# Two-layer transformer forward pass with sparse attention and gated feed-forward

A Trainium2 kernel in raw Bass, and a series of changes to it. Each change is traced through the code, then its result is given.

SP streams weight chunks through a four-slot ring `w_raw`; ACT rounds each chunk into `w_hi`, DVE writes the remainder into `w_lo`, and PE multiplies group after group into the `acc` banks. Activations are transposed on PE into the four `T` banks and split the same way, ACT's `high` first and DVE's `low` after it. Semaphores order the hand-overs, among them `split_full`, `split_hi` and `split_lo` for the activation blocks, `w_loaded`, `w_split_hi`, `w_split_lo` and `w_used` for the weights. A table `at`, indexed by chunk number, tells each engine which attention, pooling, normalisation or gating step to run between chunks. Before the first group PE transposes blocks 0 to 3 of the input, and the steps of chunks 0 and 1 transpose blocks 4 to 7.

## The inputs

The reference program's inputs, by name, type and shape:

~~~text
x: float32 [1, 256, 2048]
attn_norm_g: float32 [2048]
w_in: float32 [2048, 5200]
pool_w: float32 [4, 256, 256]
pool_scale: float32 [1024]
q_norm_g: float32 [128]
k_norm_g: float32 [128]
w_out: float32 [2048, 2048]
ffn_norm_g: float32 [2048]
w_up: float32 [2048, 11264]
conv_w: float32 [3, 11264]
conv_b: float32 [11264]
w_down: float32 [5632, 2048]
positions_2: int32 [1, 256]
attn_norm_2: float32 [1, 2048]
w_in_2: float32 [1, 2048, 8000]
q_norm_2: float32 [1, 512]
w_uq_2: float32 [1, 512, 1536]
kv_norm_2: float32 [1, 256]
w_ukv_2: float32 [1, 256, 2048]
w_branch_a_2: float32 [1, 1024, 2048]
w_branch_b_2: float32 [1, 1024, 2048]
w_out_2: float32 [1, 2048, 2048]
ffn_norm_2: float32 [1, 2048]
w_gate_2: float32 [1, 2048, 5632]
w_up_2: float32 [1, 2048, 5632]
w_down_2: float32 [1, 5632, 2048]
final_norm_2: float32 [2048]
~~~

## The kernel

This version passes the check below. Parts that the changes do not touch are left out, as marked.

~~~python
import concourse.bass as bass
from concourse import mybir
from contextlib import ExitStack
import math
import numpy as np
F32 = mybir.dt.float32
F32R = mybir.dt.float32r
I32 = mybir.dt.int32
ALU = mybir.AluOpType
ACT = mybir.ActivationFunctionType
AX = mybir.AxisListType
P = 128
S = 256
NT = S // P
D = 2048
KT = D // P
CW = 512
KC = 2
RING = 4
LEAD = 3
DFF = 5632
FT = DFF // P
PAIRS = DFF // CW
HD = 128
NH = 8
TOPK = 64
IDX_HEADS, IDX_DIM = 16, 64
WINDOWS = (2, 4, 8, 16)
ROPE_A, ROPE_B = 32, 64
EPS = 1e-6
FMIN = -3.4028234663852886e38
ROPE_THETA = 500000.0
ROUND = 1.5 * 2.0 ** 23
TWO_PI = (6.28125, 1.93500518798828125e-3, 3.019915981956753e-07)
BIG = 3.3e38
KEYS = P + S
G_ATTN1, G_FFN1, G_ATTN2, G_FFN2, G_POOL, G_CQ, G_CKV, G_Q, G_K = 0, 16, 32, 48, 64, 72, 76, 78, 79
G_ROWS = 80
CONV_COL = G_ROWS
CT = 2 * DFF // P
def rel_unit(u):
    return (0, 8 * u, 8, P) if u < 2 else (1, 4 * (u - 2), 4, S)
def plan():
    groups, first, at = [], [], {}
    def group(*g):
        first.append(first[-1] + len(groups[-1][3]) if groups else 0)
        groups.append(g)
        return first[-1] + len(g[3])
    def put(n, *step):
        at.setdefault(n, []).append(step)
    whole = list(range(KT // KC))
    def copy_out(n, kind, *dest):
        put(n, "evac", kind, len(groups) - 1, *dest)
        if kind == "stage" and dest[0] in ("q1", "k1"):
            put(n + 1, "headsq", dest[0], len(groups) - 1)
            put(n + 3, "headscale", dest[0], len(groups) - 1)
            put(n + 4, "turn_copy", dest[0], len(groups) - 1)
            put(n + 5, "copy2", *dest)
        elif kind == "stage" and dest[0] in ("qa", "ka"):
            put(n + 1, "rope", "a", len(groups) - 1)
            put(n + 4, "turn_copy", dest[0], len(groups) - 1)
            put(n + 5, "copy2", *dest)
        elif kind == "stage" and dest[0] == "qr":
            put(n + 1, "rope", "b", len(groups) - 1)
            put(n + 4, "turn_copy", dest[0], len(groups) - 1)
            put(n + 5, "copy2", *dest)
        elif kind == "stage":
            put(n + 1, "turn_copy", dest[0], len(groups) - 1)
            put(n + 2, "copy2", *dest)
    def attend(a, which, pair):
        put(a, "scores", which, pair)
        put(a + 1, "mask", which)
        put(a + 2, "exp", which)
        put(a + 3, "norm", which)
        put(a + 4, "turn_p", which)
        put(a + 5, "copy_p", which)
        put(a + 6, "pv", which, pair)
        put(a + 7, "split_y", which, pair)
# ... lines 79 to 91 left out
    put(4, "rstd0")
    put(5, "turn_taps"); put(6, "copy_taps")
    for n in range(2):
        b = group("w_in", 4096 + CW * n, CW, whole, "x")
        copy_out(b, "stage", "qi", n)
        if n == 0:
            b = group("w_in", 5120, 80, whole, "x")
            put(b, "evac_kw", len(groups) - 1); put(b + 1, "turn_ki", len(groups) - 1); put(b + 2, "copy_ki")
    for u in range(6):
        put(27 + 2 * u, "rel", u); put(28 + 2 * u, "relu", u); put(28 + 2 * u, "isc", u)
    for half in range(2):
        for name, col in (("q1", 1024), ("k1", 2048), ("v1", 3072)):
            b = group("w_in", col + CW * half, CW, whole, "x")
            copy_out(b, "v" if name == "v1" else "stage", name, half)
            if name == "q1" and half == 0:
                for r, n in enumerate((7, 8, 10, 12, 13, 14, 15, 16)):
                    put(b + n, "topk", r)
                put(b + 17, "select")
    attend(50, "one", 0); attend(58, "one", 1)
    attend(70, "one", 2); attend(78, "one", 3)
    for n in range(2):
        b = group("w_in", CW * n, CW, whole, "x")
        put(b, "evac", "stage", len(groups) - 1)
        put(b + 1, "pool_d", n, len(groups) - 1); put(b + 2, "copy_d", n)
        put(b + 3, "pool_y", n); put(b + 4, "split_pool", n)
    for n in range(4):
        b = group("w_out", CW * n, CW, [0, 1, 4, 5, 6, 7, 2, 3] if n == 0 else whole, "y")
        residual(n, len(groups) - 1, b, G_FFN1)
    up1 = b
    for j in range(PAIRS):
        group("w_up", CW * j, CW, whole, "x")
        b = group("w_up", DFF + CW * j, CW, whole, "x")
    put(b + 30, "angles")
# ... lines 125 to 146 left out
    gates = [(0, 0), (1, 0), (0, 1), (1, 1), (0, 2), (1, 2), (0, 3), (1, 3)]
    for k, (ab, n) in enumerate(gates):
        if k < 4:
            b = group("w_ukv_2", CW * k, CW, [0], "ckv")
# ... lines 151 to 174 left out
    def __init__(self):
        self.now, self.i, self.per = 0, None, 0
    def value(self, more=0):
        return self.now + more + (self.i * self.per if self.per else 0)
    def sixteens(self):
        return 16 * self.now + (self.i * (16 * self.per) if self.per else 0)
    def turns(self, ring, more=0):
        assert self.per % ring == 0
        return (self.now + more) // ring + (self.i * (self.per // ring) if self.per else 0)
def two_layer_kernel(nc, a, out):
# ... lines 185 to 187 left out
    G_IN2 = [g[0] for g in groups].index("w_in_2")
    gate_groups = [g for g, v in enumerate(groups) if v[0] == "w_in_2" and v[1] >= 3904]
    ctx = ExitStack()
    with ctx:
        def sb(name, shape, dt=F32, c=ctx):
            return c.enter_context(nc.sbuf_tensor(name, shape, dt))
        def sem(name):
            return ctx.enter_context(nc.semaphore(name))
# ... lines 196 to 251 left out
        with ExitStack() as r:
            f_hi, f_lo = sb("f_hi", [P, FT, S], F32R, r), sb("f_lo", [P, FT, S], F32R, r)
        rows = stage[:, 0].rearrange("p a b -> p (a b)")
        junk = half_b.rearrange("p a b -> p (a b)")
        pbuf = half_a.rearrange("p a b -> p (a b)")[:, 0:2 * KEYS]
# ... lines 257 to 259 left out
        acc = [[ctx.enter_context(nc.psum_tensor(f"acc{g}{t}", [P, CW], F32)) for t in range(NT)] for g in range(2)]
        T = [ctx.enter_context(nc.psum_tensor(f"bank{b}", [P, CW], F32)) for b in range(4)]
        w_loaded = [sem(f"w_loaded{i}") for i in range(RING)]
        w_split_hi, w_split_lo, w_used = sem("w_split_hi"), sem("w_split_lo"), sem("w_used")
        acc_taken = [sem("acc_taken0"), sem("acc_taken1")]
        x_loaded = [sem(f"x_loaded{n}") for n in range(4)]
        const_loaded, ident_loaded, rows_loaded, taps_loaded, pool_loaded = (sem(n) for n in (
            "const_loaded", "ident_loaded", "rows_loaded", "taps_loaded", "pool_loaded"))
        fgain_loaded, stored = sem("fgain_loaded"), sem("stored")
        cols_turned, cols_ready, taps_turned, taps_ready = (sem(n) for n in ("cols_turned", "cols_ready", "taps_turned", "taps_ready"))
        gqk_ready, premultiplied, angles, tables = sem("gqk_ready"), sem("premultiplied"), sem("angles"), sem("tables")
        consts_set, squared, mean_ready, rstd_ready = sem("consts_set"), sem("squared"), sem("mean_ready"), sem("rstd_ready")
        split_full, split_hi, split_lo = sem("split_full"), sem("split_hi"), sem("split_lo")
        copy_full, copy_done = sem("copy_full"), sem("copy_done")
        heads_mean, heads_rstd, heads_scaled, roped = sem("heads_mean"), sem("heads_rstd"), sem("heads_scaled"), sem("roped")
# ... lines 275 to 304 left out
        def _(sp):
            chunk, loads = Count(), [Count() for _ in range(RING)]
            def load_x(n):
                sp.dma_start(x[:, :, n * CW:(n + 1) * CW],
                             a["x"][0].rearrange("(t p) d -> p t d", p=P)[:, :, n * CW:(n + 1) * CW]).then_inc(x_loaded[n], 16)
            def load(name, col, width, c):
                if chunk.now >= RING:
                    sp.wait_ge(w_split_lo, chunk.value(1 - RING))
                slot = chunk.now % RING
                views = weight_view(name, col, width, c)
                for k, v in enumerate(views):
                    if len(views) > 1:
                        d = w_raw[:, slot, k, 0:width]
                        d = d.rearrange("p (h e) -> p h e", h=v.shape[1])
                    else:
                        d = w_raw[:, slot, :, 0:width]
                    sp.dma_start(d, v).then_inc(w_loaded[slot], 16)
                chunk.now += 1
            def pair(j, wa, ca, wb, cb):
                for w, c0 in ((wa, ca), (wb, cb)):
                    for c in range(KT // KC):
                        load(w, j * CW + c0, CW, c)
            sp.dma_start(ident[:], a["c_ident"]).then_inc(ident_loaded, 16)
            sp.dma_start(rows[0:G_ROWS, 0:P], a["gains"]).then_inc(rows_loaded, 16)
            g = 0
            while g < len(groups):
                if g == G_UP1:
                    with_loop(sp, {"chunk": chunk}, lambda j: pair(j, "w_up", 0, "w_up", DFF), {"chunk": 16})
                    g += 2 * PAIRS
                elif g == G_UP2:
                    with_loop(sp, {"chunk": chunk}, lambda j: pair(j, "w_gate_2", 0, "w_up_2", 0), {"chunk": 16})
                    g += 2 * PAIRS
                else:
                    name, col, width, ks, _ = groups[g]
                    for c in ks:
                        if chunk.now < 4:
                            load_x(chunk.now)
                        load(name, col, width, c)
                        if name == "w_down_2" and col == 0 and c == 16:
                            sp.dma_start(fgain, a["final_norm_2"].rearrange("(a n) -> a n", a=1).to_broadcast([P, D]))\
                              .then_inc(fgain_loaded, 16)
                    g += 1
            for t in range(NT):
                for h in range(2):
                    if t == 1 and h == 1:
                        sp.wait_ge(normalised_act, 1)
                    else:
                        sp.wait_ge(normalised, 2 * t + h + 1)
                    sp.dma_start(out[0, t * P:(t + 1) * P, h * 1024:(h + 1) * 1024],
                                 x[:, t, h * 1024:(h + 1) * 1024]).then_inc(stored, 16)
            sp.wait_ge(stored, 16 * 2 * NT)
        @block.gpsimd
        def _(pool):
            pool.wait_ge(w_split_lo, 8)
            pool.dma_start(causal[:], a["c_causal"]).then_inc(const_loaded, 16)
            pool.dma_start(pool_m[:], a["c_pool"]).then_inc(const_loaded, 16)
            pool.dma_start(cos[:, 0, :], a["c_freq"]).then_inc(const_loaded, 16)
            pool.dma_start(pos_i[:], a["positions_2"][0, :].rearrange("(t p) -> p t", p=P),
                           allow_slow_non_contiguous=True).then_inc(const_loaded, 16)
            n_rstd, n_heads, n_roped, n_lat, steps = [0], [0], [0], [0], [0]
            def step(ins):
                steps[0] += 1
                ins.then_inc(pool_step, 1)
            def power(n):
                pool.wait_ge(mean_ready, n + 1)
                pool.tensor_tensor(rstd[:], meansq[:], minus_half[:, 0:NT], ALU.pow).then_inc(rstd_ready, 1)
            pool.wait_ge(consts_set, 1)
            def on_heads(kind, g):
                n_heads[0] += 1
                pool.wait_ge(heads_mean, n_heads[0])
                pool.tensor_tensor(hrstd[:].rearrange("p a b -> p (a b)"), hmean[:].rearrange("p a b -> p (a b)"),
                                   minus_half[:], ALU.pow).then_inc(heads_rstd, 1)
            def on_rstd():
                power(n_rstd[0])
                n_rstd[0] += 1
            def on_lat(kind):
                k = ("cq", "ckv").index(kind)
                n_lat[0] += 1
                pool.wait_ge(lat_mean, n_lat[0])
                pool.tensor_tensor(lrstd[:, k], lmean[:, k], minus_half[:, 0:NT], ALU.pow).then_inc(lat_rstd, 1)
# ... lines 385 to 430 left out
        def _(pe):
            chunk, group, splits, copies = Count(), Count(), Count(), Count()
            rels, atts, convs, pvs, lats = Count(), Count(), Count(), [0], []
            roped_n, scaled_n = [0], [0]
            free = {}
            def wait_bank(*banks):
                for b in banks:
                    if b in free:
                        pe.wait_ge(*free[b])
            def turn(bank, pos, src, part=P):
                return pe.transpose(T[bank][:, pos:pos + part], src, ident[0:part, 0:part])
# ... lines 442 to 465 left out
            def stream(g, width, ks, kind, need=None, steps=None, table=True):
                if g is None or g >= 2:
                    pe.wait_ge(acc_taken[group.now % 2], 2 * group.turns(2))
                for c, kc in enumerate(ks):
                    if need and c in need:
                        pe.wait_ge(*need[c])
                    pe.wait_ge(w_split_lo, chunk.value(1))
                    for k in range(KC):
                        last = columns(c, k, width, stationary(kind, kc * KC + k),
# ... lines 475 to 489 left out
            def turn_ki(g):
# ... lines 491 to 495 left out
                free[0] = (copy_done, copies.now)
            def four(bank, pick, done, n):
                for cc in range(2):
                    for t in range(NT):
                        last = turn(bank, cc * S + t * P, pick(cc, t))
                last.then_inc(done, 1)
# ... lines 502 to 563 left out
            def on_pv(which, pair):
                wait_bank(2)
                pe.wait_ge(copy_done, pvs[0])
                for j in range(2):
                    v = operands(which, pair, j)[2]
                    pe.matmul(T[2][:, j * S:(j + 1) * S], v[:, 0], pT[:, j * S:(j + 1) * S], start=True, stop=False)
                    last = pe.matmul(T[2][:, j * S + P:(j + 1) * S], v[:, 1], pT[:, 2 * S + j * P:2 * S + (j + 1) * P],
                                     start=False, stop=True)
                last.then_inc(split_full, 1)
                splits.now += 1
                free[2] = (split_lo, splits.now)
            def on_pool_d(n, g):
                pe.wait_ge(const_loaded, 16 * 4)
                wait_bank(0, 1)
                pe.wait_ge(acc_taken[g % 2], 2 * (g // 2 + 1))
                for cc in range(4):
                    o, w = T[cc // 2][:, (cc % 2) * S:(cc % 2 + 1) * S], 2 * n + cc // 2
                    st = stage[:, g % 2, :, cc * P:(cc + 1) * P]
                    pe.matmul(o, st[:, 0], pool_m[:, w, 0:S], start=True, stop=False)
                    last = pe.matmul(o[:, P:S], st[:, 1], pool_m[:, w, S:KEYS], start=False, stop=True)
                    if cc % 2:
                        last.then_inc(copy_full, 1)
                        copies.now += 1
                        free[cc // 2] = (copy_done, copies.now)
            def on_pool_y(n):
                wait_bank(2, 3)
                pe.wait_ge(copy_done, copies.now)
                pe.wait_ge(pool_loaded, 16)
                for w in range(2):
                    for dc in range(2):
                        o = T[2 + w][:, dc * S:(dc + 1) * S]
                        for cc in range(2):
                            last = pe.matmul(o, pool_w[:, 2 * n + w, cc, dc * P:(dc + 1) * P], dT[:, 2 * w + cc],
                                             start=cc == 0, stop=cc == 1)
                    last.then_inc(split_full, 1)
                    splits.now += 1
                    free[2 + w] = (split_lo, splits.now)
            def on_turn_x(n, g):
                pe.wait_ge(acc_taken[g % 2], 2 * (g // 2 + 1))
                for b in range(2):
                    wait_bank(b)
                    four(b, lambda cc, t: x[:, t, n * CW + (2 * b + cc) * P:n * CW + (2 * b + cc + 1) * P], split_full, 1)
                    splits.now += 1
                    free[b] = (split_lo, splits.now)
            def on_turn_stage(g, banks, wait):
                pe.wait_ge(*wait)
                for b in banks:
                    wait_bank(b)
                    four(b, lambda cc, t: stage[:, g % 2, t, (2 * b + cc) * P:(2 * b + cc + 1) * P], split_full, 1)
                    splits.now += 1
                    free[b] = (split_lo, splits.now)
            def on_turn_lat(kind, g):
                on_turn_stage(g, range(2 if kind == "cq" else 1), (acc_taken[g % 2], 2 * (g // 2 + 1)))
                lats.append(splits.now)
            def on_turn_mix(g):
                mix_n[0] += 1
                on_turn_stage(0, range(2), (mixed, mix_n[0]))
            def on_turn_kr():
# ... lines 622 to 626 left out
                copies.now += 1
                free[0] = (copy_done, copies.now)
            def on_turn_kn(k, g):
                wait_bank(0)
                pe.wait_ge(acc_taken[g % 2], 2 * (g // 2 + 1))
                four(0, lambda cc, t: stage[:, g % 2, t, 2 * cc * P:(2 * cc + 1) * P], copy_full, 1)
                copies.now += 1
                free[0] = (copy_done, copies.now)
            mix_n = [0]
            mine = {"turn_taps": on_turn_taps, "turn_ki": turn_ki, "turn_copy": turn_copy, "rel": on_rel, "scores": on_scores,
                    "turn_p": on_turn_p, "pv": on_pv, "pool_d": on_pool_d, "pool_y": on_pool_y,
                    "turn_x": on_turn_x, "turn_lat": on_turn_lat, "turn_mix": on_turn_mix,
                    "turn_kr": on_turn_kr, "turn_kn": on_turn_kn}
            def run(n):
                for step_, *args in at.get(n, []):
                    if step_ in mine:
                        mine[step_](*args)
            pe.wait_ge(rows_loaded, 16)
            pe.wait_ge(ident_loaded, 16)
            turn(0, 0, rows[0:G_ROWS, 0:P], G_ROWS).then_inc(cols_turned, 1)
            free[0] = (cols_ready, 1)
            def turn_input(n):
                pe.wait_ge(x_loaded[n], 16)
                for m in (2 * n, 2 * n + 1):
                    b = (m + 1) % 4
                    wait_bank(b)
                    four(b, lambda cc, t: x[:, t, (2 * m + cc) * P:(2 * m + cc + 1) * P], split_full, 1)
                    splits.now += 1
                    free[b] = (split_lo, splits.now)
            turn_input(0)
            turn_input(1)
            def turned(par, banks, done):
                for b in banks:
                    four(b, lambda cc, t: stage[:, par, t, (2 * (b % 2) + cc) * P:(2 * (b % 2) + cc + 1) * P], done, 1)
            def taken_before(par):
                pe.wait_ge(acc_taken[par], 2 * group.turns(2, -1) + 2)
            def turn_conv(par, banks, first=False):
                taken_before(par)
                if first:
                    wait_bank(*banks)
                else:
                    pe.wait_ge(conv_done, convs.value())
                turned(par, banks, conv_full)
                convs.now += 2
            def turn_product(par):
                taken_before(par)
                pe.wait_ge(split_lo, splits.value())
                turned(0, (0, 1), split_full)
                splits.now += 2
            def feed_forward(layer, need):
                par = group.now % 2
                whole = list(range(KT // KC))
                def pair(j):
                    first = isinstance(j, int)
                    if layer == 1:
                        gate_steps = {} if first else {1: lambda: turn_conv(1 - par, (2, 3))}
                        value_steps = {1: lambda: turn_conv(par, (0, 1), first)}
                    else:
                        gate_steps, value_steps = {} if first else {1: lambda: turn_product(1 - par)}, {}
                    stream(None, CW, whole, "x", need if first else None, gate_steps, first)
                    stream(None, CW, whole, "x", None, value_steps, first)
                if layer == 1:
                    wait_bank(2, 3)
                counts = {"chunk": chunk, "group": group, "splits": splits, "convs": convs}
                per = {"chunk": 16, "group": 2, "splits": 0 if layer == 1 else 2,
                       "convs": 4 if layer == 1 else 0}
                with_loop(pe, counts, pair, per)
                return {1: lambda: turn_conv(1 - par, (2, 3)) if layer == 1 else turn_product(1 - par)}
            g, steps = 0, None
            while g < len(groups):
                name, col, width, ks, kind = groups[g]
                now, need = splits.now, {}
                if g == 0:
                    need = {c: (split_lo, c + 1) for c in range(8)}
                    steps = {0: lambda: turn_input(2), 1: lambda: turn_input(3)}
                elif name == "w_out" and col == 0:
                    need = {0: (split_lo, 13), 5: (split_lo, 14), 6: (split_lo, 15), 7: (split_lo, 16)}
                elif g in (G_UP1, G_UP2, G_IN2) or name == "w_out_2" and col == 0:
                    need = {0: (split_lo, now), 6: (split_lo, now + 1), 7: (split_lo, now + 2)}
                elif name == "w_down" and col == 0:
                    need = {c: (f_ready, c // 2 + 1) for c in range(0, FT // KC, 2)}
                elif name == "w_down_2" and col == 0:
                    need = {c: (split_lo, now - 2 * (PAIRS - 1) + c + 1) for c in range(FT // KC)}
                elif name == "w_uq_2" and col == 0:
                    need = {0: (split_lo, lats[0])}
                elif name == "w_ukv_2" and col == 0:
                    need = {0: (split_lo, lats[1])}
                elif name == "w_branch_a_2" and col == 0:
                    need = {0: (split_lo, now)}
                if g in (G_UP1, G_UP2):
                    steps = feed_forward(1 if g == G_UP1 else 2, need)
# ... lines 718 to 725 left out
        def _(act):
            chunk, loads, group = Count(), [Count() for _ in range(RING)], Count()
            splits, copies, convs, hiddens, silus = Count(), Count(), Count(), Count(), Count()
            n_rstd, n_squared, n_att, n_rel, n_lat = [0], [0], [0], [0], [0]
            def split(name, width):
                slot = chunk.now % RING
                loads[slot].now += 2 if name == "w_uq_2" else 1
                act.wait_ge(w_loaded[slot], loads[slot].sixteens())
                if chunk.per or chunk.now >= RING:
                    act.wait_ge(w_used, chunk.value(1 - RING))
                act.activation(w_hi[:, slot, :, 0:width], w_raw[:, slot, :, 0:width], ACT.Copy).then_inc(w_split_hi, 1)
                chunk.now += 1
            def finished(g):
                act.wait_ge(w_used, first[g] + len(groups[g][3]))
            def taken(g):
                return acc_taken[g % 2], 2 * (g // 2 + 1)
# ... lines 742 to 767 left out
            def copied(out_, bank, width=CW, scale=1.0):
                copies.now += 1
                act.wait_ge(copy_full, copies.now)
                act.activation(out_, T[bank][:, 0:width], ACT.Copy, scale=scale).then_inc(copy_done, 1)
            def on_copy_ki():
                copied(kiT[:], 0, S)
# ... lines 774 to 797 left out
            def on_copy_p(which):
                copied(pT[:, 0:2 * S], 0)
                copied(pT[:, 2 * S:3 * S], 1, S)
            def on_copy_d(n):
                for b in range(2):
                    copied(dT[:, 2 * b:2 * b + 2].rearrange("p a b -> p (a b)"), b)
# ... lines 804 to 809 left out
            def on_copy_kn(k):
                copied(knT[:, k % 2].rearrange("p a b -> p (a b)"), 0)
            def high(outs, bank, gain=None):
                splits.now += 1
                act.wait_ge(split_full, splits.now)
                n = len(outs)
                for k, o in enumerate(outs):
                    w = CW // n
                    scale = 1.0 if gain is None else cols[:, gain + k:gain + k + 1]
                    last = act.activation(o, T[bank][:, k * w:(k + 1) * w], ACT.Copy, scale=scale)
                last.then_inc(split_hi, 1)
            def on_split_y(which, pair):
                k = 2 * pair + (0 if which == "moba" else 8)
                high([y_hi[:, k:k + 2].rearrange("p a b -> p (a b)")], 2)
            def on_split_x(n, gain, b):
                k = 4 * n + 2 * b
                high([xT_hi[:, k], xT_hi[:, k + 1]], b, gain + k)
            def on_split_pool(n):
                for w in range(2):
                    k = 4 * n + 2 * w
                    high([y_hi[:, k], y_hi[:, k + 1]], 2 + w, G_POOL + k)
            def on_split_lat(kind):
                o, gain = (cqT, G_CQ) if kind == "cq" else (ckvT, G_CKV)
                for b in range(2 if kind == "cq" else 1):
                    high([o[:, 0, 2 * b], o[:, 0, 2 * b + 1]], b, gain + 2 * b)
            def on_split_mix(n):
                for b in range(2):
                    high([m_hl[:, n, 0, 2 * b:2 * b + 2].rearrange("p a b -> p (a b)")], b)
# ... lines 838 to 843 left out
            def on_square(g, n):
                act.wait_ge(*taken(g))
                for t in range(NT):
                    square(x[:, t, n * CW:(n + 1) * CW], t, sumsq[:, t, n:n + 1], g > G_UP2)
            def on_lat_square(kind, g):
                act.wait_ge(*taken(g))
                k, w = (0, 512) if kind == "cq" else (1, 256)
                for t in range(NT):
                    square(stage[:, g % 2, t, 0:w], t, lsum[:, k, t:t + 1])
            def on_square0(n):
                for t in range(NT):
                    square(x[:, t, n * CW:(n + 1) * CW], t, sumsq[:, t, n:n + 1])
            def on_rstd():
                n_rstd[0] += 1
            def on_copy_taps():
                act.wait_ge(taps_turned, 1)
                act.activation(cols[:, CONV_COL:CONV_COL + 4 * CT], T[0][:, 0:4 * CT], ACT.Copy).then_inc(taps_ready, 1)
            def on_angles():
                act.wait_ge(angles, 1)
                act.activation(sin[:], sin[:], ACT.Sin).then_inc(tables, 1)
                act.activation(cos[:], cos[:], ACT.Sin).then_inc(tables, 1)
            def on_sigmoid(n):
                for k in range(2):
                    act.wait_ge(acc_taken[k], last_gate[k])
                v = gate[:, n].rearrange("p a b c -> p (a b c)")
                act.activation(v, v, ACT.Sigmoid).then_inc(gates_open, 1)
            mine = {"evac": on_evac, "copy_ki": on_copy_ki, "copy2": on_copy2, "relu": on_relu, "exp": on_exp,
                    "copy_p": on_copy_p, "copy_d": on_copy_d, "copy_kr": on_copy_kr, "copy_kn": on_copy_kn,
                    "split_y": on_split_y, "split_x": on_split_x, "split_pool": on_split_pool,
                    "split_lat": on_split_lat, "split_mix": on_split_mix, "square": on_square,
                    "lat_square": on_lat_square, "rstd": on_rstd, "sigmoid": on_sigmoid,
                    "square0": on_square0, "rstd0": on_rstd, "copy_taps": on_copy_taps, "angles": on_angles}
            def run(n):
                for step_, *args in at.get(n, []):
                    if step_ in mine:
                        mine[step_](*args)
            act.dma_start(rows[0:CT, P:5 * P].rearrange("p (k c) -> p k c", c=P),
                          a["taps"].rearrange("k (r c) -> r k c", c=P)).then_inc(taps_loaded, 16)
            act.wait_ge(cols_turned, 1)
            act.activation(cols[:, 0:G_ROWS], T[0][:, 0:G_ROWS], ACT.Copy).then_inc(cols_ready, 1)
            act.wait_ge(cols_ready, 1)
            for m in range(KT // 2):
                high([xT_hi[:, 2 * m], xT_hi[:, 2 * m + 1]], (m + 1) % 4, G_ATTN1 + 2 * m)
                if m % 2:
                    split("w_in", groups[0][2])
            def evac_hidden(par):
                act.wait_ge(w_used, chunk.value(-LEAD - 1))
                act.wait_ge(rstd_ready, n_rstd[0])
                for t in range(NT):
                    act.activation(stage[:, par, t], acc[par][t][:], ACT.Copy, scale=rstd[:, t:t + 1]).then_inc(acc_taken[par], 1)
            def seed(bank, dest, j, base):
                convs.now += 1
                act.wait_ge(taps_ready, 1)
                act.wait_ge(conv_full, convs.value())
                for cc in range(2):
                    k = CONV_COL + base + 2 * (bank % 2) + cc
                    last = act.activation(dest[:, 2 * (bank % 2) + cc], T[bank][:, cc * S:(cc + 1) * S], ACT.Identity,
                                          scale=cols[:, bass.ds(j * 4 + (k + 2 * CT), 1)],
                                          bias=cols[:, bass.ds(j * 4 + (k + 3 * CT), 1)])
                last.then_inc(conv_seeded, 1)
            def silu():
                act.wait_ge(conv_done, convs.value())
                act.activation(half_a, half_a, ACT.Silu).then_inc(silu_done, 1)
            def hidden_high(j):
                hiddens.now += 1
                act.wait_ge(hidden, hiddens.value())
                act.activation(f_hi[:, bass.ds(j * 4, 4)], half_b, ACT.Copy).then_inc(hidden_hi, 1)
# ... lines 911 to 916 left out
            def product_high(j):
                for b in range(2):
                    splits.now += 1
                    act.wait_ge(split_full, splits.value())
                    act.activation(f_hi[:, bass.ds(j * 4 + 2 * b, 2)].rearrange("p a b -> p (a b)"), T[b][:], ACT.Copy).then_inc(split_hi, 1)
            def feed_forward(layer, g0):
                par = g0 % 2
                def value_steps(j):
                    if layer == 1:
                        return {0: lambda: evac_hidden(1 - par), 2: lambda: seed(2, half_b, j, FT),
                                3: lambda: seed(3, half_b, j, FT), 5: lambda: hidden_high(j)}
                    return {2: lambda: product_high(j)}
                def pair(j):
                    first_ = isinstance(j, int)
                    steps = {} if first_ else value_steps(j - 1)
                    if layer == 1:
                        steps.update({8: lambda: evac_hidden(par), 10: lambda: seed(0, half_a, j, 0),
                                      11: lambda: seed(1, half_a, j, 0), 12: silu})
                    else:
                        steps.update({8: lambda: gate_silu(par)})
                    for c in range(2 * KT // KC):
                        split("w_up", CW)
                        if first_:
# ... lines 940 to 942 left out
                counts = {"chunk": chunk, "splits": splits, "convs": convs, "hiddens": hiddens}
                counts.update({f"load{k}": loads[k] for k in range(RING)})
                per = {"chunk": 16, "splits": 0 if layer == 1 else 2, "convs": 4 if layer == 1 else 0,
                       "hiddens": 1 if layer == 1 else 0}
                per.update({f"load{k}": 16 // RING for k in range(RING)})
                with_loop(act, counts, pair, per)
                return value_steps(PAIRS - 1)
# ... lines 950 to 973 left out
        def _(dve):
# ... lines 975 to 978 left out
            def link(ins):
                ins.then_inc(dve_step, 1)
                step_n.now += 1
            def linked():
                dve.wait_ge(dve_step, step_n.value())
            def split(width):
                slot = chunk.now % RING
                chunk.now += 1
                dve.wait_ge(w_split_hi, chunk.value())
                dve.tensor_tensor(w_lo[:, slot, :, 0:width], w_raw[:, slot, :, 0:width],
                                  w_hi[:, slot, :, 0:width].bitcast(F32), ALU.subtract).then_inc(w_split_lo, 1)
            def finished(g):
                dve.wait_ge(w_used, first[g] + len(groups[g][3]))
# ... lines 992 to 1047 left out
            def on_select():
                linked()
                link(dve.tensor_tensor(sel[:], picked[:, (TOPK // 8 - 1) % 2], isc[:], ALU.is_lt))
                linked()
                link(dve.tensor_scalar(sel[:], sel[:], 0.5, BIG, ALU.subtract, ALU.mult))
# ... lines 1053 to 1078 left out
            def low(outs, his, bank, gain=None):
                splits.now += 1
                dve.wait_ge(split_hi, splits.now)
                n = len(outs)
                for k, (o, h) in enumerate(zip(outs, his)):
                    w = CW // n
                    b = T[bank][:, k * w:(k + 1) * w]
                    if gain is None:
                        last = dve.tensor_tensor(o, b, h.bitcast(F32), ALU.subtract)
                    else:
                        last = dve.scalar_tensor_tensor(o, b, cols[:, gain + k:gain + k + 1], h.bitcast(F32),
                                                        ALU.mult, ALU.subtract)
                last.then_inc(split_lo, 1)
            def on_split_y(which, pair):
                k = 2 * pair + (0 if which == "moba" else 8)
                low([y_lo[:, k:k + 2].rearrange("p a b -> p (a b)")], [y_hi[:, k:k + 2].rearrange("p a b -> p (a b)")], 2)
            def on_split_x(n, gain, b):
                k = 4 * n + 2 * b
                low([xT_lo[:, k], xT_lo[:, k + 1]], [xT_hi[:, k], xT_hi[:, k + 1]], b, gain + k)
            def on_split_pool(n):
                for w in range(2):
                    k = 4 * n + 2 * w
                    low([y_lo[:, k], y_lo[:, k + 1]], [y_hi[:, k], y_hi[:, k + 1]], 2 + w, G_POOL + k)
            def on_split_lat(kind):
                o, gain = (cqT, G_CQ) if kind == "cq" else (ckvT, G_CKV)
                for b in range(2 if kind == "cq" else 1):
                    low([o[:, 1, 2 * b], o[:, 1, 2 * b + 1]], [o[:, 0, 2 * b], o[:, 0, 2 * b + 1]], b, gain + 2 * b)
            def on_split_mix(n):
                for b in range(2):
                    v = m_hl[:, n, :, 2 * b:2 * b + 2].rearrange("p s a b -> p s (a b)")
                    low([v[:, 1]], [v[:, 0]], b)
            def on_res(g, n):
                finished(g)
                for t in range(NT):
                    v = x[:, t, n * CW:(n + 1) * CW]
                    dve.tensor_tensor(v, acc[g % 2][t][:], v, ALU.add).then_inc(acc_taken[g % 2], 1)
            def mean(sums):
                dve.wait_ge(squared, sums)
                link(dve.tensor_reduce(meansq[:], sumsq[:], AX.X, ALU.add))
                linked()
                dve.tensor_scalar(meansq[:], meansq[:], 1.0 / D, EPS, ALU.mult, ALU.add).then_inc(mean_ready, 1)
# ... lines 1120 to 1142 left out
            def on_rstd():
                n_squared[0] += 8
                mean(n_squared[0])
# ... lines 1146 to 1150 left out
            def on_turn_kr():
                dve.memset(krT[:], 0.0).then_inc(kr_zeroed, 1)
# ... lines 1153 to 1159 left out
            def on_mix_b(n, g):
# ... lines 1161 to 1166 left out
                    last = dve.tensor_tensor(stage[:, 0, t], gate[:, n, 0, t], gate[:, n, 1, t], ALU.add)
                last.then_inc(mixed, 1)
            mine = {"evac_kw": on_evac_kw, "headsq": on_headsq, "headscale": on_headscale, "isc": on_isc, "topk": on_topk,
                    "select": on_select, "mask": on_mask, "norm": on_norm, "split_y": on_split_y, "split_x": on_split_x,
                    "split_pool": on_split_pool, "split_lat": on_split_lat, "split_mix": on_split_mix, "res": on_res,
                    "rstd": on_rstd, "lat_rstd": on_lat_rstd, "mix_a": on_mix_a, "turn_kr": on_turn_kr, "mix_b": on_mix_b,
                    "rstd0": on_rstd, "angles": on_angles, "times_gain": on_times_gain}
            def run(n):
                for step_, *args in at.get(n, []):
                    if step_ in mine:
                        mine[step_](*args)
            dve.memset(minus_half[:], -0.5).then_inc(consts_set, 1)
            dve.wait_ge(cols_ready, 1)
            for m in range(KT // 2):
                low([xT_lo[:, 2 * m], xT_lo[:, 2 * m + 1]], [xT_hi[:, 2 * m], xT_hi[:, 2 * m + 1]], (m + 1) % 4, G_ATTN1 + 2 * m)
                if m % 2:
                    split(groups[0][2])
            dve.tensor_tensor(gqk[:], cols[:, G_Q:G_Q + 1], cols[:, G_K:G_K + 1], ALU.mult).then_inc(gqk_ready, 1)
            def convolve(bank, dest, j, base):
                seeds.now += 1
                dve.wait_ge(conv_seeded, seeds.value())
                for tap, back in ((1, 1), (0, 2)):
                    for cc in range(2):
                        k = CONV_COL + base + 2 * (bank % 2) + cc + tap * CT
                        o = dest[:, 2 * (bank % 2) + cc, back:S]
                        last = dve.scalar_tensor_tensor(o, T[bank][:, cc * S:(cc + 1) * S - back],
                                                        cols[:, bass.ds(j * 4 + k, 1)], o, ALU.mult, ALU.add)
                        if tap:
                            link(last)
                    if tap:
                        linked()
                last.then_inc(conv_done, 1)
                convs.now += 1
# ... lines 1200 to 1218 left out
            def product_low(j):
                for b in range(2):
                    splits.now += 1
                    dve.wait_ge(split_hi, splits.value())
                    v = bass.ds(j * 4 + 2 * b, 2)
                    dve.tensor_tensor(f_lo[:, v].rearrange("p a b -> p (a b)"), T[b][:],
                                      f_hi[:, v].rearrange("p a b -> p (a b)").bitcast(F32), ALU.subtract).then_inc(split_lo, 1)
            def feed_forward(layer, g0):
                par = g0 % 2
                def value_steps(j):
                    if layer == 1:
                        return {2: lambda: convolve(2, half_b, j, FT), 3: lambda: convolve(3, half_b, j, FT),
                                4: multiply, 6: lambda: hidden_low(j)}
                    return {0: lambda: product(1 - par), 2: lambda: product_low(j)}
                def pair(j):
                    first_ = isinstance(j, int)
                    steps = {} if first_ else value_steps(j - 1)
                    if layer == 1:
                        steps.update({10: lambda: convolve(0, half_a, j, 0), 11: lambda: convolve(1, half_a, j, 0)})
                    for c in range(2 * KT // KC):
                        split(CW)
                        if first_:
# ... lines 1241 to 1273 left out
_WHOLE = ["x", "w_in", "pool_w", "w_out", "w_up", "w_down", "positions_2", "final_norm_2"]
_LAYER = ["w_in_2", "w_uq_2", "w_ukv_2", "w_branch_a_2", "w_branch_b_2", "w_out_2", "w_gate_2", "w_up_2", "w_down_2"]
_GAINS = ["attn_norm_g", "ffn_norm_g", "attn_norm_2", "ffn_norm_2", "pool_scale", "q_norm_2", "kv_norm_2", "q_norm_g", "k_norm_g"]
# ... lines 1277 to 1288 left out
def kernel(**inputs):
# ... lines 1290 to 1296 left out
    for name, value in (laid_out | shape_constants()).items():
        value = np.ascontiguousarray(value)
        arrays[f"in_{name}"] = value
        view = nc.dram_tensor(f"in_{name}", value.shape, mybir.dt.from_np(value.dtype), kind="ExternalInput").ap()
        views[name] = view[0] if name in _LAYER else view
    out = nc.dram_tensor("out_0", (1, S, D), F32, kind="ExternalOutput").ap()
# ... lines 1303 to 1306 left out
~~~

## The check

Each version is built for the chip and then run in the instruction-level simulator with its race detector on. The run must end, and the outputs must be finite and agree with the reference within bounds. A version can fail by a data race (a PSUM bank conflict among them), a semaphore race, a deadlock, NaN or inf, wrong values, a read of memory that it has not written, or a refusal by the build. The simulator fills memory that was never written with NaN and refuses most reads of bytes that still belong to an earlier tile.

## Change 1, to the kernel above

~~~diff
--- before.py
+++ after.py
@@ -645,16 +645,13 @@
             pe.wait_ge(ident_loaded, 16)
             turn(0, 0, rows[0:G_ROWS, 0:P], G_ROWS).then_inc(cols_turned, 1)
             free[0] = (cols_ready, 1)
-            def turn_input(n):
-                pe.wait_ge(x_loaded[n], 16)
-                for m in (2 * n, 2 * n + 1):
-                    b = (m + 1) % 4
-                    wait_bank(b)
-                    four(b, lambda cc, t: x[:, t, (2 * m + cc) * P:(2 * m + cc + 1) * P], split_full, 1)
-                    splits.now += 1
-                    free[b] = (split_lo, splits.now)
-            turn_input(0)
-            turn_input(1)
+            for m in range(KT // 2):
+                pe.wait_ge(x_loaded[m // 2], 16)
+                b = (m + 1) % 4
+                wait_bank(b)
+                four(b, lambda cc, t: x[:, t, (2 * m + cc) * P:(2 * m + cc + 1) * P], split_full, 1)
+                splits.now += 1
+                free[b] = (split_lo, splits.now)
             def turned(par, banks, done):
                 for b in banks:
                     four(b, lambda cc, t: stage[:, par, t, (2 * (b % 2) + cc) * P:(2 * (b % 2) + cc + 1) * P], done, 1)
@@ -698,7 +695,6 @@
                 now, need = splits.now, {}
                 if g == 0:
                     need = {c: (split_lo, c + 1) for c in range(8)}
-                    steps = {0: lambda: turn_input(2), 1: lambda: turn_input(3)}
                 elif name == "w_out" and col == 0:
                     need = {0: (split_lo, 13), 5: (split_lo, 14), 6: (split_lo, 15), 7: (split_lo, 16)}
                 elif g in (G_UP1, G_UP2, G_IN2) or name == "w_out_2" and col == 0:
@@ -884,7 +880,7 @@
             act.wait_ge(cols_ready, 1)
             for m in range(KT // 2):
                 high([xT_hi[:, 2 * m], xT_hi[:, 2 * m + 1]], (m + 1) % 4, G_ATTN1 + 2 * m)
-                if m % 2:
+                if m < RING:
                     split("w_in", groups[0][2])
             def evac_hidden(par):
                 act.wait_ge(w_used, chunk.value(-LEAD - 1))
@@ -1179,7 +1175,7 @@
             dve.wait_ge(cols_ready, 1)
             for m in range(KT // 2):
                 low([xT_lo[:, 2 * m], xT_lo[:, 2 * m + 1]], [xT_hi[:, 2 * m], xT_hi[:, 2 * m + 1]], (m + 1) % 4, G_ATTN1 + 2 * m)
-                if m % 2:
+                if m < RING:
                     split(groups[0][2])
             dve.tensor_tensor(gqk[:], cols[:, G_Q:G_Q + 1], cols[:, G_K:G_K + 1], ALU.mult).then_inc(gqk_ready, 1)
             def convolve(bank, dest, j, base):
~~~

The change issues all eight input transposes on PE before the first group's matmuls and has ACT and DVE split the first four weight chunks after blocks 0 to 3 instead of after odd blocks. Two things are to be checked: whether each `wait_bank` before a reused bank is met without a circular wait through `split`, and whether the four early splits use loaded, distinct `w_raw` slots in matching order.

The loop writes banks 1, 2, 3, 0, 1, 2, 3, 0. Block 3 waits `cols_ready` at 1, raised by ACT before its own loop; blocks 4 to 7 wait `split_lo` at 1, 2, 3 and 4. Count m + 1 comes from DVE's `low` for block m, which itself waits for ACT's `high` on that bank, so both readers are finished. Between these calls each engine runs a `split`. ACT's waits only for `w_loaded`, since `chunk.now >= RING` is false for chunks 0 to 3, and DVE's waits for the `w_split_hi` that ACT raises at the same place. No matmul is awaited, so `split_lo` reaches 4 while PE is still in the loop and `split_full` reaches 8.

SP's `load` for chunks 0 to 3 skips its `w_split_lo` wait, and they fill slots 0 to 3. Each `loads[slot].sixteens()` is 16 on first use. `m < RING` is true for four blocks and `m % 2` was true for four, so both engines enter the main schedule with `chunk` at 4.

Verdict: it passes the check.

Result: the version passed the check.

## Change 2, to the kernel above

~~~diff
--- before.py
+++ after.py
@@ -698,7 +698,6 @@
                 now, need = splits.now, {}
                 if g == 0:
                     need = {c: (split_lo, c + 1) for c in range(8)}
-                    steps = {0: lambda: turn_input(2), 1: lambda: turn_input(3)}
                 elif name == "w_out" and col == 0:
                     need = {0: (split_lo, 13), 5: (split_lo, 14), 6: (split_lo, 15), 7: (split_lo, 16)}
                 elif g in (G_UP1, G_UP2, G_IN2) or name == "w_out_2" and col == 0:
@@ -1179,7 +1178,7 @@
             dve.wait_ge(cols_ready, 1)
             for m in range(KT // 2):
                 low([xT_lo[:, 2 * m], xT_lo[:, 2 * m + 1]], [xT_hi[:, 2 * m], xT_hi[:, 2 * m + 1]], (m + 1) % 4, G_ATTN1 + 2 * m)
-                if m % 2:
+                if m < RING:
                     split(groups[0][2])
             dve.tensor_tensor(gqk[:], cols[:, G_Q:G_Q + 1], cols[:, G_K:G_K + 1], ALU.mult).then_inc(gqk_ready, 1)
             def convolve(bank, dest, j, base):
~~~

The change removes the `steps` entry that calls `turn_input(2)` and `turn_input(3)` in the first group, and moves DVE's first four weight splits to blocks 0 to 3. Two things are to be checked: whether DVE's `split` gets each `w_split_hi` count without a circular wait on ACT, and whether PE issues a `split_full` increment for each of the eight `high` calls.

DVE now runs `low` and then `split` for each of blocks 0 to 3, so its third `split`, after block 2, waits for `w_split_hi` at 3. ACT keeps `if m % 2:`, so its splits come after blocks 1, 3, 5 and 7. Counts 1 and 2 need `high` for no block past 3. Count 3 needs `high` for blocks 4 and 5 first, and those wait for `split_full` at 5 and 6.

On PE, `turn_input(0)` and `turn_input(1)` raise `split_full` four times. The deleted entry held the calls for blocks 4 to 7, so PE goes straight into the first group.

Chunks 0 and 1 find `w_split_lo` at 2. Chunk 2 has `split_lo` at 3 but waits for `w_split_lo` at 3. DVE owes that count and waits for `w_split_hi` 3; ACT owes that and waits for `split_full` 5; any further increment of `split_full` stands behind PE's own wait. The three engines hold each other, and Pool's wait for `w_split_lo` 8 is never met.

Verdict: it deadlocks.

Result: the version deadlocked.

~~~text
DeadlockException: Deadlock detected!
simulate(): machine quiescent with 54 timeline(s) still parked — deadlock:
  core 0 I-12575: parked on SemWait { wait: SyncWait { sync_type: semaphore, id: 104, ant_name: Some("w_split_hi"), wait_mode: sem_ge_imm, wait_value: Some(3), wait_reg: None }, receive_overhead_ns: 7 }
  core 0 I-12577: parked on DeviceAcquire { device: Engine { engine: DVE, component: WAIT_STAGE }, role: OTHER, parts: DeviceParts { mask: 65535, mode: 0 } }
  core 0 I-12578: parked on DeviceAcquire { device: Engine { engine: DVE, component: WAIT_STAGE }, role: OTHER, parts: DeviceParts { mask: 65535, mode: 0 } }
  core 0 I-12580: parked on DeviceAcquire { device: Engine { engine: DVE, component: WAIT_STAGE }, role: OTHER, parts: DeviceParts { mask: 65535, mode: 0 } }
[cut]
~~~

## Change 3, on top of change 1

~~~diff
--- before.py
+++ after.py
@@ -104,9 +104,9 @@
             b = group("w_in", col + CW * half, CW, whole, "x")
             copy_out(b, "v" if name == "v1" else "stage", name, half)
             if name == "q1" and half == 0:
-                for r, n in enumerate((7, 8, 10, 12, 13, 14, 15, 16)):
-                    put(b + n, "topk", r)
-                put(b + 17, "select")
+                for r in range(TOPK // 8):
+                    put(b + 8 + r, "topk", r)
+                put(b + 16, "select")
     attend(50, "one", 0); attend(58, "one", 1)
     attend(70, "one", 2); attend(78, "one", 3)
     for n in range(2):
@@ -324,8 +324,6 @@
                 for w, c0 in ((wa, ca), (wb, cb)):
                     for c in range(KT // KC):
                         load(w, j * CW + c0, CW, c)
-            sp.dma_start(ident[:], a["c_ident"]).then_inc(ident_loaded, 16)
-            sp.dma_start(rows[0:G_ROWS, 0:P], a["gains"]).then_inc(rows_loaded, 16)
             g = 0
             while g < len(groups):
                 if g == G_UP1:
@@ -355,7 +353,6 @@
             sp.wait_ge(stored, 16 * 2 * NT)
         @block.gpsimd
         def _(pool):
-            pool.wait_ge(w_split_lo, 8)
             pool.dma_start(causal[:], a["c_causal"]).then_inc(const_loaded, 16)
             pool.dma_start(pool_m[:], a["c_pool"]).then_inc(const_loaded, 16)
             pool.dma_start(cos[:, 0, :], a["c_freq"]).then_inc(const_loaded, 16)
@@ -873,6 +870,8 @@
                 for step_, *args in at.get(n, []):
                     if step_ in mine:
                         mine[step_](*args)
+            act.dma_start(ident[:], a["c_ident"]).then_inc(ident_loaded, 16)
+            act.dma_start(rows[0:G_ROWS, 0:P], a["gains"]).then_inc(rows_loaded, 16)
             act.dma_start(rows[0:CT, P:5 * P].rearrange("p (k c) -> p k c", c=P),
                           a["taps"].rearrange("k (r c) -> r k c", c=P)).then_inc(taps_loaded, 16)
             act.wait_ge(cols_turned, 1)
~~~

The change runs the `topk` rounds at consecutive steps with `select` one step earlier, moves the `ident` and `rows` loads to ACT's queue, and drops Pool's initial `w_split_lo` wait. Two things are to be checked: whether every `topk` round falls after the last `isc` and before `select`, and whether all moved or earlier DMAs write free buffers whose readers wait for their semaphores.

Each printed `w_in` group takes eight chunks, and `q1` half 0 is the fourth, so its `b` is 32. The six `isc` steps sit at 28, 30 and on to 38. The rounds now fall at 40 to 47 in order 0 to 7, `select` at 48, and the first `mask` at 51. `on_select` opens with `linked()`, which waits for `dve_step` at its full count before reading `picked[:, (TOPK // 8 - 1) % 2]` and `isc`. The sequence holds.

ACT's loads of `ident` and `rows` keep their own semaphores, and PE waits for 16 on each before the first `turn`. The gains fill columns 0 to 127 of `rows` and the taps 128 to 639, so the two never overlap. Pool's dropped wait stood at the eighth weight split, when `x`, `xT_hi`, `xT_lo` and the weight ring are still in use; the constants share no byte with them. `on_pool_d` waits for `16 * 4`, all that four DMAs add, so an earlier start cannot expose unloaded data to it.

Verdict: it passes the check.

Result: the version passed the check.

## Change 4, to the kernel above

~~~diff
--- before.py
+++ after.py
@@ -324,8 +324,6 @@
                 for w, c0 in ((wa, ca), (wb, cb)):
                     for c in range(KT // KC):
                         load(w, j * CW + c0, CW, c)
-            sp.dma_start(ident[:], a["c_ident"]).then_inc(ident_loaded, 16)
-            sp.dma_start(rows[0:G_ROWS, 0:P], a["gains"]).then_inc(rows_loaded, 16)
             g = 0
             while g < len(groups):
                 if g == G_UP1:
@@ -355,7 +353,6 @@
             sp.wait_ge(stored, 16 * 2 * NT)
         @block.gpsimd
         def _(pool):
-            pool.wait_ge(w_split_lo, 8)
             pool.dma_start(causal[:], a["c_causal"]).then_inc(const_loaded, 16)
             pool.dma_start(pool_m[:], a["c_pool"]).then_inc(const_loaded, 16)
             pool.dma_start(cos[:, 0, :], a["c_freq"]).then_inc(const_loaded, 16)
@@ -877,6 +874,8 @@
                 for step_, *args in at.get(n, []):
                     if step_ in mine:
                         mine[step_](*args)
+            act.dma_start(ident[:], a["c_ident"]).then_inc(ident_loaded, 16)
+            act.dma_start(rows[0:G_ROWS, 0:P], a["gains"]).then_inc(rows_loaded, 16)
             act.dma_start(rows[0:CT, P:5 * P].rearrange("p (k c) -> p k c", c=P),
                           a["taps"].rearrange("k (r c) -> r k c", c=P)).then_inc(taps_loaded, 16)
             act.wait_ge(cols_turned, 1)
@@ -884,7 +883,7 @@
             act.wait_ge(cols_ready, 1)
             for m in range(KT // 2):
                 high([xT_hi[:, 2 * m], xT_hi[:, 2 * m + 1]], (m + 1) % 4, G_ATTN1 + 2 * m)
-                if m % 2:
+                if m < RING:
                     split("w_in", groups[0][2])
             def evac_hidden(par):
                 act.wait_ge(w_used, chunk.value(-LEAD - 1))
~~~

The change moves the `ident` and `rows` loads to ACT's queue, drops Pool's initial `w_split_lo` wait, and has ACT alone split weights after blocks 0 to 3. Two things are to be checked: whether ACT's new order completes with DVE's odd-block splits and PE's `turn_input` steps without a circular wait, and whether the constants' destinations are free when Pool's DMAs start.

ACT's four early splits wait only for `w_loaded`, because `chunk.now >= RING` is false, and fill slots 0 to 3. `w_split_hi` therefore reaches 4 before `high` of block 4. DVE splits after blocks 1, 3, 5 and 7 and finds counts 1 to 4 there. PE's chunk 0 needs `w_split_lo` 1, which follows `low` of block 1. Then `turn_input(2)` waits for `split_lo` 1 and 2 and raises `split_full` to 6. Chunk 1 needs `w_split_lo` 2, after `low` of block 3; `turn_input(3)` waits for `split_lo` 3 and 4 and raises 8. Chunks 2 and 3 need the splits behind blocks 5 and 7, whose transposes are already issued. Each wait looks back only.

Pool's four destinations were loaded after the eighth weight split, with `x`, `xT_hi`, `xT_lo` and the weight ring still in use, so they share no bytes with those start-up tensors. `on_pool_d` waits for all 64 of `const_loaded`. ACT's two loads go to `ident` and columns 0 to 127 of `rows`, clear of the taps at 128 to 639; PE waits for both.

Verdict: it passes the check.

Result: the version passed the check.

## Change 5, on top of change 1

~~~diff
--- before.py
+++ after.py
@@ -324,8 +324,6 @@
                 for w, c0 in ((wa, ca), (wb, cb)):
                     for c in range(KT // KC):
                         load(w, j * CW + c0, CW, c)
-            sp.dma_start(ident[:], a["c_ident"]).then_inc(ident_loaded, 16)
-            sp.dma_start(rows[0:G_ROWS, 0:P], a["gains"]).then_inc(rows_loaded, 16)
             g = 0
             while g < len(groups):
                 if g == G_UP1:
@@ -355,7 +353,6 @@
             sp.wait_ge(stored, 16 * 2 * NT)
         @block.gpsimd
         def _(pool):
-            pool.wait_ge(w_split_lo, 8)
             pool.dma_start(causal[:], a["c_causal"]).then_inc(const_loaded, 16)
             pool.dma_start(pool_m[:], a["c_pool"]).then_inc(const_loaded, 16)
             pool.dma_start(cos[:, 0, :], a["c_freq"]).then_inc(const_loaded, 16)
@@ -873,6 +870,8 @@
                 for step_, *args in at.get(n, []):
                     if step_ in mine:
                         mine[step_](*args)
+            act.dma_start(ident[:], a["c_ident"]).then_inc(ident_loaded, 16)
+            act.dma_start(rows[0:G_ROWS, 0:P], a["gains"]).then_inc(rows_loaded, 16)
             act.dma_start(rows[0:CT, P:5 * P].rearrange("p (k c) -> p k c", c=P),
                           a["taps"].rearrange("k (r c) -> r k c", c=P)).then_inc(taps_loaded, 16)
             act.wait_ge(cols_turned, 1)
~~~

The change issues the `ident` and `rows` loads from ACT's queue instead of SP's and lets Pool start its constant loads without waiting on `w_split_lo`. Two things are to be checked: whether `causal`, `pool_m`, `cos` and `pos_i` are free at the start and read only after `const_loaded` is complete, and whether PE's first transposes wait for `ident_loaded` and `rows_loaded`.

Four Pool DMAs fill `causal`, `pool_m`, part of `cos` and `pos_i`, each adding 16 to `const_loaded`. The removed wait placed them after eight weight splits. At that point `x` still carries the residual, `xT_hi` and `xT_lo` still serve the following `w_in` groups, the weight ring is in use, `ident` still serves later transposes, and `stage`, which `rows` views, is still to be written, so the four share no byte with these. On the read side, `on_pool_d` waits for `16 * 4`. The Trainium skill's page "DMA: Bandwidth & Descriptors" says only the full increment of a DMA means its data has landed; 64 is the full increment of all four. The diff edits no reader, and the same total simply arrives sooner.

PE opens with `pe.wait_ge(rows_loaded, 16)` and `pe.wait_ge(ident_loaded, 16)`, ahead of the first `turn` and of the eight-block loop. ACT issues both loads before its own first wait, `cols_turned`, so no circle forms. The gains go to columns 0 to 127 of `rows` and the taps to 128 to 639, so ACT's two writes into `rows` stay apart.

Verdict: it passes the check.

Result: the version passed the check.

## Change 6, to the kernel above

~~~diff
--- before.py
+++ after.py
@@ -698,7 +698,6 @@
                 now, need = splits.now, {}
                 if g == 0:
                     need = {c: (split_lo, c + 1) for c in range(8)}
-                    steps = {0: lambda: turn_input(2), 1: lambda: turn_input(3)}
                 elif name == "w_out" and col == 0:
                     need = {0: (split_lo, 13), 5: (split_lo, 14), 6: (split_lo, 15), 7: (split_lo, 16)}
                 elif g in (G_UP1, G_UP2, G_IN2) or name == "w_out_2" and col == 0:
@@ -884,7 +883,7 @@
             act.wait_ge(cols_ready, 1)
             for m in range(KT // 2):
                 high([xT_hi[:, 2 * m], xT_hi[:, 2 * m + 1]], (m + 1) % 4, G_ATTN1 + 2 * m)
-                if m % 2:
+                if m < RING:
                     split("w_in", groups[0][2])
             def evac_hidden(par):
                 act.wait_ge(w_used, chunk.value(-LEAD - 1))
~~~

The change removes the `steps` entry that calls `turn_input(2)` and `turn_input(3)` in the first group, and moves ACT's first four weight splits to blocks 0 to 3. Two things are to be checked: whether every `split_full` count that `high` awaits is produced by a transpose on PE, and whether ACT's `split` order supplies `w_split_hi` for DVE's odd-block splits with `w_raw` loaded.

ACT's `high` for block m waits for `split_full` at m + 1, up to 8. PE's two remaining calls, `turn_input(0)` and `turn_input(1)`, transpose blocks 0 to 3 and raise it to 4. The deleted entry made the calls for blocks 4 to 7, so ACT stops in `high` of block 4, waiting for 5.

By then ACT has run all four early splits: each waits only for `w_loaded`, and SP loads chunks 0 to 3 without a wait. `w_split_hi` stands at 4, enough for DVE's four odd-block splits, so this order is sound. DVE runs two of them, behind blocks 1 and 3, and `w_split_lo` becomes 2. Its `low` of block 4 then waits for `split_hi` at 5.

PE passes chunks 0 and 1. At chunk 2 `split_lo` 3 is there, but `w_split_lo` must be 3, and that split stands behind DVE's blocks 4 and 5. DVE waits for ACT, ACT for a fifth transpose, and PE sits at chunk 2 with all its later transposes behind that wait. Nothing moves again.

Verdict: it deadlocks.

Result: the version deadlocked.

~~~text
DeadlockException: Deadlock detected!
simulate(): machine quiescent with 53 timeline(s) still parked — deadlock:
  core 0 I-12578: parked on SemWait { wait: SyncWait { sync_type: semaphore, id: 133, ant_name: Some("split_hi"), wait_mode: sem_ge_imm, wait_value: Some(5), wait_reg: None }, receive_overhead_ns: 7 }
  core 0 I-12579: parked on DeviceAcquire { device: Engine { engine: DVE, component: WAIT_STAGE }, role: OTHER, parts: DeviceParts { mask: 65535, mode: 0 } }
  core 0 I-12581: parked on DeviceAcquire { device: Engine { engine: DVE, component: WAIT_STAGE }, role: OTHER, parts: DeviceParts { mask: 65535, mode: 0 } }
  core 0 I-12582: parked on DeviceAcquire { device: Engine { engine: DVE, component: WAIT_STAGE }, role: OTHER, parts: DeviceParts { mask: 65535, mode: 0 } }
[cut]
~~~
